# A change to a kernel

A Trainium2 kernel in raw Bass. Each change is traced through the code before it is run; then its result is given, and at the end why.

## The inputs

From the reference program:

~~~python
D_MODEL = 1024
BATCH = 1
SEQ = 128
DEPTH = 1
DEC_BATCH = 1
DEC_SEQ = 512
PAST_LEN = 128
GRID_W = 64
RMS_EPS = 1e-6
S5_WIDTH = D_MODEL // 2
S5_GROUP = 16
S5_GROUPS = S5_WIDTH // S5_GROUP
S5_STATE = 64
HG_HEADS = 4
HG_DK = 128
HG_DV = (D_MODEL // 2) // HG_HEADS
HG_WIDTH = HG_HEADS * HG_DV
HG_KW = HG_HEADS * HG_DK
HG_CHUNK = 64
N_EXPERTS = 16
N_GROUPS = 4
EXPERTS_PER_GROUP = N_EXPERTS // N_GROUPS
TOP_K = 2
D_FF = D_MODEL
MOE_BLOCK = 128
IN_COLS = S5_WIDTH + 3 * HG_KW + 2 * HG_WIDTH + 2 * D_MODEL
IN_SPLITS = (S5_WIDTH, S5_WIDTH + HG_KW, S5_WIDTH + 2 * HG_KW, S5_WIDTH + 3 * HG_KW,
             S5_WIDTH + 3 * HG_KW + HG_WIDTH, S5_WIDTH + 3 * HG_KW + 2 * HG_WIDTH,
             S5_WIDTH + 3 * HG_KW + 2 * HG_WIDTH + D_MODEL)
kernel_name = 'hybrid_s5_hgrn2_moe_diffusion_step'
~~~

The reference program's inputs, by name, type and shape:

~~~text
x_prompt: float32 [1, 128, 1024]
x_sample: float32 [1, 512, 1024]
state_s5_re: float32 [1, 1, 2, 32, 64]
state_s5_im: float32 [1, 1, 2, 32, 64]
state_hg: float32 [1, 1, 2, 4, 128, 128]
c: float32 [1, 1024]
c_ctx: float32 [1024]
w_ada: float32 [1, 1024, 6144]
b_ada: float32 [1, 6144]
norm1_w: float32 [1, 1024]
norm2_w: float32 [1, 1024]
w_in: float32 [1, 1024, 5120]
s5_lam_re: float32 [1, 2, 32, 64]
s5_lam_im: float32 [1, 2, 32, 64]
s5_log_step: float32 [1, 2, 32]
s5_b_re: float32 [1, 32, 64, 16]
s5_b_im: float32 [1, 32, 64, 16]
s5_c_re: float32 [1, 32, 16, 64]
s5_c_im: float32 [1, 32, 16, 64]
s5_d: float32 [1, 32, 16]
s5_w_glu: float32 [1, 512, 512]
s5_b_glu: float32 [1, 512]
hg_lb_logits: float32 [1, 2, 512]
hg_norm_w: float32 [1, 512]
w_br_s5: float32 [1, 512, 1024]
w_br_hg: float32 [1, 512, 1024]
w_out: float32 [1, 1024, 1024]
router_w: float32 [1024, 16]
router_b: float32 [16]
moe_w_gate: float32 [1, 16, 1024, 1024]
moe_w_up: float32 [1, 16, 1024, 1024]
moe_w_down: float32 [1, 16, 1024, 1024]
norm_f_w: float32 [1024]
~~~

## The kernel

This version passes the check below. Parts that the changes do not touch are left out, as marked.

~~~python
import itertools
import numpy as np
import concourse.bass as bass
from concourse import mybir
from contextlib import ExitStack
F32 = mybir.dt.float32
I32 = mybir.dt.int32
U8 = mybir.dt.uint8
ALU = mybir.AluOpType
ACT = mybir.ActivationFunctionType
AX = mybir.AxisListType
P = 128
D = 1024
KD = D // P
# ... lines 15 to 17 left out
HALF = TOK // 2
CH = TOK // P
# ... lines 20 to 32 left out
LEVELS = 7
SMALL_LEVELS = 5
TILE = 32
EXPERTS, EGROUPS, EPG = 16, 4, 4
MB = 64
OVER = (2 * TOK - EXPERTS) // MB
NBLK = EXPERTS + OVER
X_ROWS = (NBLK + 2) * MB
# ... lines 41 to 47 stand in the diff
T_G = (54, 59, 64, 69)
TILES = T_MERGE + 3 * KD
RING = 6
GRP = 4
ADA_LATER = 8
K_STEP = 10
SMALL = {}
_at = 0
# ... lines 56 to 61 left out
SMALL_COLS = _at
CONST = {"ident": (0, 128), "ones": (128, 128), "before": (256, 128), "lower": (384, 16), "eps": (400, 1),
         "select": (402, 2), "ident32": (404, 32)}
CONST_COLS = 448
def hybrid_step(nc, x_t, x_rows, pos_rows, small, const, masks, stream, w_out, norm_f, hg_state, router_w,
                w_gate, w_up, w_down, y_rows, s5_new, hg_new):
    ctx = ExitStack()
    with ctx:
        def sem(name):
            return ctx.enter_context(nc.semaphore(name))
        base = nc.sbuf_base
        base = (base + 63) // 64 * 64
        def at(name, offset, shape, dt=F32):
            return nc.alloc_sbuf_tensor_at(name, shape, dt, offset=base + offset)
# ... lines 76 to 83 left out
        sm = put("small_params", [P, SMALL_COLS])
# ... lines 85 to 105 left out
        ring0 = top[0]
        ring = put("weight_ring", [P, RING, KD, P])
        qs0 = top[0]
# ... lines 109 to 113 left out
        pool0 = top[0]
# ... lines 115 to 123 left out
        end = top[0]
        top[0] = end + 2048
# ... lines 126 to 129 left out
        assert base + end <= nc.sbuf_usable_end, (base + end, nc.sbuf_usable_end)
# ... lines 131 to 133 left out
        rms = at("rms", qs0, [P, 2, HALF])
# ... lines 135 to 140 left out
        ys0 = end - 4 * TOK * 4
        y_s5 = at("y_s5", ys0, [P, 4, TOK])
        qd = [at("q_fwd", pool0, [P, HEADS, TOK]), at("q_bwd", pool0 + 10240, [P, HEADS, TOK])]
        kd = [at("k_fwd", pool0 + 20480, [P, HEADS, TOK]), at("k_bwd", pool0 + 30720, [P, HEADS, TOK])]
        k_sum = at("k_sum", ys0, [P, HEADS, TOK])
        k_both = [at("k_both0", pool0 + 40960, [P, HEADS, TOK]), at("k_both1", pool0 + 61440, [P, HEADS, TOK])]
        q_both = [at("q_both0", pool0 + 51200, [P, HEADS, TOK]), at("q_both1", pool0 + 71680, [P, HEADS, TOK])]
        att = at("att", pool0 + 40960, [P, CH, HEADS, P])
        kd_t = at("kd_t", pool0 + 51200, [P, 4, HEADS, P])
        st = at("hg_states", pool0 + 61440, [P, 2, CH, HEADS, P])
        assert pool0 + 61440 + 20480 <= ys0
        g_hg = at("g_out", qs0, [P, HEADS, TOK])
        o_sq = at("o_squared", pool0 + 30720, [P, 2, HEADS, P])
        orms = at("o_rms", pool0 + 34816, [P, 2, HEADS, P])
        o_sb = at("o_sb", pool0 + 38912, [P, HEADS, P])
        y_hg = at("y_hg", pool0 + 20480, [P, HEADS, TOK])
        merged = at("merged", qs0, [P, KD, TOK])
        gates = at("gates", qs0 + 20480, [P, 2, 2, 2, HALF])
        mtmp = at("merge_tmp", qs0 + 30720, [P, 2, HALF])
        diag = at("row_diag", qs0 + 33280, [P, 2, 512])
        a2_row = at("scale2_row", pool0, [P, 2, D])
        b2_row = at("shift2_row", pool0 + 8192, [P, 2, D])
        wo = at("w_out_sb", pool0 + 30720, [P, KD, D])
        xp = at("x_and_pos", pool0 + 63488, [P, 2, 2, D])
        x2 = at("x2", small_end, [P, CH, D])
        g2_row = at("gate2_row", ring0, [P, 2, D])
# ... lines 167 to 174 stand in the diff
        pick_t = at("last_tokens_t", qs0, [P, 2, CH, P])
        ada_rows = at("ada_rows", end, [P, GRP * P])
        assert base + end + 2048 <= nc.sbuf_usable_end
        ada_rows1 = [at(f"ada_rows1_{i}", pool0 + 2048 * i, [P, GRP * P]) for i in range(4)]
        ada_rows2 = [ada_rows, ada_rows_b]
        rt = at("router_tiles", gone, [P, 24, CH * EXPERTS])
        rcmp = at("router_compare", gone + 24 * 320, [P, 2, CH * EXPERTS * EPG])
        rint = at("router_ints", gone + 24 * 320 + 2560, [P, 80], I32)
        rw_scaled = at("router_w_scaled", end + 4096, [P, 2, KD, 32])
        rw_shift = at("router_w_shift", end + 6144, [P, KD, 2, EXPERTS])
        rbias = at("router_bias", end + 7168, [P, 2, EXPERTS])
        raw = at("router_raw", end + 7296, [P, CH, EXPERTS])
        part = at("router_parts", end + 7616, [P, 2, P])
        assert end + 7616 + 1024 <= top[0]
        rms2 = at("row_rms", gone + 24 * 320 + 2560 + 320, [P, 8 * CH])
        rw = at("router_w_sb", gone + 24 * 320 + 2560 + 512, [P, KD, EXPERTS])
        assert gone + 24 * 320 + 2560 + 512 + 512 <= small_end
        w_slot = [at(f"expert_w{s}", end - s * 4096, [P, KD, P]) for s in range(3 * KF)]
        x_blk = at("x_block", qs0, [P, D])
        x_blk_t = at("x_block_t", qs0 + 4096, [P, KD, MB])
        act_t = at("act_t", qs0 + 6144, [P, KF, MB])
        y_blk = at("y_block", qs0 + 8192, [P, 512])
        silu = at("silu_tmp", qs0 + 10240, [P, 2, MB])
# ... lines 198 to 205 stand in the diff
        ps = ctx.enter_context(nc.psum_tensor("ps", [P, 8, 512], F32))
        def pair(job):
            n = job % 3
            return ps[:, 2 * n:2 * n + 2, 0:HALF]
        def pair_flat(job):
            n = job % 3
            return ps[:, 2 * n:2 * n + 2, :]
        def bank(job):
            return ps[:, 6 + job % 2, :]
        u_dram = nc.dram_tensor("u_scratch", [4, P, BLK, NB], F32, kind="Internal").ap()
        g_dram = nc.dram_tensor("g_scratch", [GROUPS, GC, BLK, NB], F32, kind="Internal").ap()
        x_sorted = nc.dram_tensor("x_sorted", [X_ROWS, D], F32, kind="Internal").ap()
        y_sorted = nc.dram_tensor("y_sorted", [Y_ROWS, D], F32, kind="Internal").ap()
# ... lines 219 to 231 left out
        x_scattered = sem("x_scattered")
        gu_in = [sem(f"gu_in{s}") for s in range(KF)]
        dn_in = [sem(f"dn_in{s}") for s in range(KF)]
        stage_in = [sem(f"stage_in{s}") for s in range(STAGED)]
        stage_full = sem("stage_full")
        slot_free = sem("slot_free")
        slot_filled = sem("slot_filled")
        gate_free = sem("gate_free")
        route_ready = sem("route_ready")
        gu_done = sem("gu_done")
        down_done = sem("down_done")
# ... lines 243 to 247 left out
        act_took = sem("act_took")
# ... lines 249 to 262 left out
        rw_ready = sem("rw_ready")
        raw_logit = sem("raw_logit")
        x_blk_in = sem("x_blk_in")
        y_copied = sem("y_copied")
        xt_done = sem("xt_done")
        y_stored = sem("y_stored")
        y_zeroed = sem("y_zeroed")
        blocks_done = sem("blocks_done")
# ... lines 271 to 276 stand in the diff
        y_last_ready = sem("y_last_ready")
        summed = sem("summed")
        c_ready = sem("c_ready")
        step_ready = sem("step_ready")
        lb_sub = sem("lb_sub")
        lb_exp = sem("lb_exp")
        x_ready = sem("x_ready")
        rms_log = sem("rms_log")
# ... lines 285 to 298 left out
        xt_copied = sem("xt_copied")
# ... lines 300 to 315 left out
        prod_ready = sem("prod_ready")
# ... lines 317 to 328 left out
        def par(name):
            a, m = SMALL[name]
            return sm[:, a:a + m]
# ... lines 332 to 337 left out
        ident, ones = con("ident"), con("ones")
        TOTAL, DEST = NBLK, NBLK + 1
        START = DEST + 2 * CH
        EXPERT = START + EXPERTS
        LAST2 = EXPERT + EXPERTS
        IN_MERGE = 12
        Y_ZERO = (EXPERTS - 2) * MB
        ZEROED = 16 * ((X_ROWS + P - 1) // P + (Y_ROWS - Y_ZERO + P - 1) // P - 2)
        H2_JOBS = "T0 L0 T1 L1 T2 L2 T3 L3 T4 L4".split()
        def h2_job(kind, c):
            return A["h2t"] + H2_JOBS.index(kind + str(c))
# ... lines 349 to 378 left out
        def _(sp):
            sp.dma_start(sm[:, :], small).then_inc(small_in, 16)
# ... lines 381 to 385 left out
            with sp.Fori(1, TILES // RING) as i:
                for s in range(RING):
                    sp.wait_ge(tile_used, i * RING + (s - RING + 1))
                    sp.dma_start(ring[:, s, :, :], stream[bass.ds(i * RING + s, 1), :, :, :]
# ... lines 390 to 399 left out
            sp.wait_ge(tile_used, TILES)
            sp.dma_start(nf_row[:, :], norm_f[0:1, :].partition_broadcast(P)).then_inc(norm_f_in, 16)
            def first_expert(slots):
                for n in slots:
                    f, kind = n // 3, n % 3
                    sp.dma_start(w_slot[n][:, :, :], (w_gate, w_up, w_down)[kind][0, f, :, :, :])\
                        .then_inc(dn_in[f] if kind == 2 else gu_in[f], 16)
# ... lines 407 to 436 stand in the diff
                    if f > staged // 2:
                        sp.wait_ge(gu_done, b * KF + (f + 1))
                    sp.dma_start(w_slot[3 * f][:, :, :], w_gate[bass.ds(e, 1), f, :, :, :]
# ... lines 440 to 456 stand in the diff
            sp.wait_ge(out_done, 16 * CH)
            sp.wait_ge(s5_out, 16)
        def dest(c, j):
            return rint[:, DEST + CH * j + c:DEST + 1 + CH * j + c]
        def toeplitz(eng, which, loaded):
            for s in which:
                lo = (BLK - 1 - s) * GC
# ... lines 464 to 467 left out
        def _(pool):
            steps = [0]
            def done(ins):
                steps[0] += 1
                ins.then_inc(pool_step, 1)
                pool.wait_ge(pool_step, steps[0])
# ... lines 474 to 476 left out
            pool.wait_ge(act_took, A["u"] + 4)
# ... lines 478 to 484 left out
            for r in range(0, X_ROWS, P):
                n = min(P, X_ROWS - r)
                pool.dma_start(x_sorted[r:r + n, :].rearrange("r (h d) -> r h d", h=2), bc(zero[0:n, :], 1, 2))\
# ... lines 488 to 498 left out
            for n in range(4):
                pool.wait_ge(act_took, mid_job("Y", n) + 1)
# ... lines 501 to 512 left out
            for d in range(2):
                pool.dma_start(hg_new[d, :, :, :].rearrange("h d v -> d h v"), st[:, d, SCH, :, :])\
                    .then_inc(hg_out, 16)
            pool.dma_start(rw[:, :, :], router_w).then_inc(rw_in, 16)
            pool.wait_ge(zeroed, ZEROED)
            pool.wait_ge(dest_ready, 1)
            pool.wait_ge(h2_ready, CH)
            for c in range(CH):
# ... lines 521 to 531 stand in the diff
                    f = s // 2
                    pool.wait_ge(stage_in[s], n * 16)
                    pool.sem_inc(stage_full, 1)
                    if s % 2 == 0:
                        pool.wait_ge(gu_done, b * KF + (f + 1))
                        pool.sem_inc(slot_free, 1)
                    nc.gpsimd.tensor_copy(w_slot[3 * f + s % 2][:, :, :].rearrange("p k c -> p (k c)"), stage[s])\
                        .then_inc(slot_filled, 1)
            stored = pool.value_load(rint[0:1, LAST2:LAST2 + 1], min_val=EXPERTS - 2, max_val=NBLK - 2)
            pool.wait_ge(y_stored, stored * 32 + 32)
            pool.sem_inc(blocks_done, 1)
            pool.wait_ge(blocks_done, 1)
            for c in range(CH):
                if c >= 2:
                    pool.wait_ge(got_used, c - 1)
                for j in range(2):
                    pool.indirect_dma_start(out=got[2 * (c % 2) + j], out_offset=None, in_=y_sorted,
                                            in_offset=bass.IndirectOffsetOnAxis(ap=dest(c, j), axis=0))\
                        .then_inc(got_in[c], 16)
        @block.scalar
        def _(act):
            eps = con("eps")
            act.wait_ge(small_in, 16)
# ... lines 555 to 560 left out
            def take(job, out, func, src=None, **kw):
                act.wait_ge(for_act, job + 1)
                nc.scalar.activation(out, pair(job) if src is None else src, func, **kw).then_inc(act_took, 1)
            def take_rows(job, out, count):
                take(job, out[:, 0:count * P], ACT.Copy, pair_flat(job)[:, 0, 0:count * P])
# ... lines 566 to 575 left out
            nc.scalar.activation(rms[:, :, :], pair(A["ss1"]), ACT.Ln, scale=1.0 / D, bias=eps).then_inc(rms_log, 1)
# ... lines 577 to 579 left out
            act.sem_inc(act_took, 1)
# ... lines 581 to 591 left out
            for m in range(4):
                act.wait_ge(for_act, A["u"] + m + 1)
                for a in range(2):
                    last = nc.scalar.activation(u_perm[:, m, :, a * (NB // 2):(a + 1) * (NB // 2)],
                                                pair(A["u"] + m)[:, a, :].rearrange("p (b s) -> p s b", s=BLK), ACT.Copy)
                last.then_inc(act_took, 1)
            act.wait_ge(mask_ready, 1)
            for c in range(CH):
                take(A["v"] + c, v[:, c, :], ACT.Copy, pair_flat(A["v"] + c)[:, 0, :])
            for n in range(8):
                d, ri, half = n // 4, n // 2 % 2, n % 2
                job = A["gt"] + n
                take(job, gt[d][:, ri, 8 * half:8 * half + 8, :].rearrange("p (a i) c -> p a (i c)", a=2), ACT.Copy,
                     pair_flat(job))
            for n in range(8):
# ... lines 607 to 613 left out
                nc.scalar.activation(xh[:, 1:SB, c0:c0 + 8].rearrange("p s (a i) -> p a i s", a=2), one, ACT.Copy)
                nc.scalar.activation(xh[:, SB + 1:NB + 1, c0:c0 + 8].rearrange("p s (a i) -> p a i s", a=2), two,
                                     ACT.Copy).then_inc(act_took, 1)
# ... lines 617 to 638 left out
            def join(level, pieces):
                half = 1 << level
                for p in pieces:
# ... lines 642 to 646 left out
                    nc.scalar.activation(sides(to[level % 2], half)[side], sides(src, half)[side], ACT.Copy)\
                        .then_inc(both_ready, 1)
            def take_keys(d):
                for n in range(4):
# ... lines 651 to 653 left out
                    take(job, kd_t[:, n, :, :].rearrange("p h d -> p (h d)"), ACT.Copy, pair_flat(job)[:, 0, :])
# ... lines 655 to 697 left out
            def rstd_o(*chunks):
# ... lines 699 to 704 left out
                for c in chunks:
                    act.wait_ge(act_took, squares_job(c) + 1)
                    nc.scalar.activation(orms[:, c % 2, :, :], orms[:, c % 2, :, :], ACT.Exp, scale=-0.5)\
                        .then_inc(rstd_ready, 1)
            def take_gate(n):
                take(gate_job(n), gates[:, n // 2 % 2, n % 2, :, :], ACT.Sigmoid)
# ... lines 711 to 726 left out
            def square2(c):
                act.wait_ge(x2_ready, c + 1)
                nc.scalar.activation(h2[:, c, :], x2[:, c, :], ACT.Square, accum_out=rms2[:, c:c + 1])\
                    .then_inc(ss2_sum, 1)
                act.wait_ge(ss2_sum, c + 1)
                nc.scalar.activation(rms2[:, 8 + c:9 + c], rms2[:, c:c + 1], ACT.Sqrt, scale=1.0 / D, bias=eps)\
                    .then_inc(ss2_ready, 1)
            def take_h2(c):
                job = h2_job("T", c)
                act.wait_ge(for_act, job + 1)
                nc.scalar.activation(h2_t[c][:, :, :].rearrange("p (a k) t -> p a k t", a=2),
                                     pair_flat(job).rearrange("p a (k t) -> p a k t", t=P), ACT.Copy)\
                    .then_inc(act_took, 1)
            def take_logit(c):
                job = h2_job("L", c)
                if c >= 2:
                    act.wait_ge(for_dve, wo_job(f"S{c - 2}") + 1)
                take(job, part[:, c % 2, :], ACT.Copy, pair_flat(job)[:, 0, 0:P])
# ... lines 745 to 751 left out
            take_h2(2)
            square2(3)
            take_logit(2)
            take_h2(3)
            take_logit(3)
            square2(4)
            take_h2(4)
            take_logit(4)
# ... lines 760 to 780 stand in the diff
                    act.wait_ge(xt_done, i + 2)
                    copy_x()
                    act.dma_start(x_blk[0:MB, :], x_sorted[bass.ds(i * MB + 2 * MB, MB), :]).then_inc(x_blk_in, 16)
                    take_gates(lambda f: i * KF + (KF + f), range(1))
                    act.wait_ge(y_copied, i + 2)
                    for half in range(2):
                        act.dma_start(y_sorted[bass.ds(i * MB, MB), 512 * half:512 * half + 512],
                                      y_blk[MB * half:MB * half + MB, :]).then_inc(y_stored, 16)
                act.nop()
            for u in range(2):
                take_gates(lambda f: last2 * KF + (u * KF + f), range(1, KF))
                act.wait_ge(xt_done, last2 + (u + 2))
                copy_x()
                act.dma_start(x_blk[0:MB, :], x_sorted[bass.ds(last2 * MB + (u + 2) * MB, MB), :]).then_inc(x_blk_in, 16)
                if u == 0:
                    take_gates(lambda f: last2 * KF + (KF + f), range(1))
            act.wait_ge(x_blk_in, last2 * 16 + 48)
            act.wait_ge(pick_turned, 1)
            turned = pick_t[:, :, :, :].rearrange("p u c t -> p (u c t)")
            nc.scalar.activation(turned[:, 0:512], ps[:, 7, :], ACT.Copy)
            nc.scalar.activation(turned[:, 512:1024], ps[:, 5, :], ACT.Copy)
            nc.scalar.activation(turned[:, 1024:1280], ps[:, 6, 0:256], ACT.Copy).then_inc(pick_taken, 1)
            nc.scalar.activation(rms2[:, 32:33], eps, ACT.Sqrt)
            for c in range(CH):
# ... lines 805 to 808 left out
                nc.scalar.activation(rms2[:, 24 + c:25 + c], rms2[:, 16 + c:17 + c], ACT.Sqrt, scale=1.0 / D, bias=eps)\
                    .then_inc(fss_ready, 1)
        @block.vector
        def _(dve):
            steps = [0]
            vec = nc.vector
            def note(ins):
                steps[0] += 1
                ins.then_inc(dve_step, 1)
            def settle():
                dve.wait_ge(dve_step, steps[0])
            def done(ins):
                note(ins)
                settle()
# ... lines 823 to 833 left out
            def norm2(c):
# ... lines 835 to 837 left out
                done(vec.scalar_tensor_tensor(h2[:, c, :], x2[:, c, :], rms2[:, 8 + c:9 + c], a2_row[:, cv, :],
                                                    ALU.mult, ALU.mult))
                vec.tensor_tensor(h2[:, c, :], h2[:, c, :], b2_row[:, cv, :], ALU.add).then_inc(h2_ready, 1)
# ... lines 841 to 954 left out
            def take_kernels():
                for n in range(4):
# ... lines 957 to 959 left out
                    cols = kc[:, 4 * (n // 2) + n % 2:4 * (n // 2) + n % 2 + 3:2, :]
                    note(vec.tensor_copy(cols[:, :, 0:P], src[:, :, 1, :]))
                    note(vec.tensor_copy(cols[:, :, P:KW], src[:, :, 0, GC:P]))
                    settle()
                    mid = cols[:, :, P - GC:P]
# ... lines 965 to 986 left out
            dve.wait_ge(act_took, A["x"] + 8)
# ... lines 988 to 1012 left out
            dve.wait_ge(act_took, A["ff"] + 4)
            bound_below(0)
            dve.wait_ge(act_took, fb_job(3) + 1)
            bound_below(1)
            def gate_s5(m):
                dve.wait_ge(act_took, mid_job("G", m) + 1)
# ... lines 1019 to 1107 left out
            for m in range(HEADS):
                dve.wait_ge(act_took, q_job(m) + 1)
# ... lines 1110 to 1153 left out
            for j in range(4):
                rows = slice(TILE * j, TILE * j + TILE)
# ... lines 1156 to 1167 left out
            dve.wait_ge(act_took, mid_job("O", 3) + 1)
# ... lines 1169 to 1182 left out
            def make_diag(n):
                src = ROWS[n // 4][1][:, 4 * (n % 2):4 * (n % 2) + 4, n // 2 % 2]
                vec.tensor_tensor(diag[:, n % 2, :].rearrange("p (k t) -> p k t", k=4), bc(ident, 1, 4), bc(src, 2, P),
# ... lines 1186 to 1197 left out
            for m in range(KD):
                for w in range(2):
                    dve.wait_ge(act_took, gate_job(2 * m + w) + 1)
                    for a in range(2):
# ... lines 1202 to 1204 left out
                        took(vec.tensor_tensor(out, bank(job)[:, 0:HALF], gates[:, m % 2, w, a, :], ALU.mult), job)
# ... lines 1206 to 1223 left out
            for c in range(CH):
# ... lines 1225 to 1228 left out
                for half in range(2):
                    job = wo_job(f"W{c}{half}")
                    cols = slice(512 * half, 512 * half + 512)
                    dve.wait_ge(for_dve, job + 1)
                    took(vec.tensor_tensor(x2[:, c, cols], bank(job), g1_row[:, cv, cols], ALU.mult), job)
# ... lines 1234 to 1297 left out
            note(vec.tensor_tensor(pick0[:, :, :], bc(par("count")[:, 0:MB], 1, CH), bc(tile3(N_POS)[:, :, 0], 2, MB),
                                   ALU.is_equal))
            settle()
            vec.tensor_tensor(pick0[:, :, :], pick0[:, :, :], bc(tile3(N_M)[:, :, 0], 2, MB), ALU.mult)\
                .then_inc(pick0_ready, 1)
            cnt, ov, inc, ob, start, after = (rt[:, n, 0:16] for n in (N_CNT, N_OV, N_INC, N_OB, N_START, N_AFTER))
            more = TOK // MB - 1
            over = rcmp[:, 0, 0:EXPERTS * more].rearrange("p (e j) -> p e j", e=EXPERTS)
            done(vec.tensor_scalar(ov, cnt, 1.0 / MB, None, ALU.mult))
            done(vec.tensor_tensor(over, bc(ov, 2, more), bc(par("count")[:, 1:1 + more], 1, EXPERTS), ALU.is_gt))
            done(vec.tensor_reduce(ov, over, AX.X, ALU.add))
            place, key, turn = (rt[:, N_GR, 20 + 16 * j:36 + 16 * j] for j in range(3))
            ids = par("count")[:, 0:EXPERTS]
            sq1, sq2 = (rcmp[:, j, 0:EXPERTS * EXPERTS].rearrange("p (e o) -> p e o", e=EXPERTS) for j in range(2))
            done(vec.scalar_tensor_tensor(key, cnt, float(EXPERTS), ids, ALU.mult, ALU.add))
# ... lines 1313 to 1322 stand in the diff
            done(vec.tensor_tensor(start, ob, place, ALU.add))
            note(vec.scalar_tensor_tensor(after, start, 1.0, ov, ALU.add, ALU.add))
            done(vec.scalar_tensor_tensor(tile3(N_ROW), bc(start, 1, CH), float(MB), tile3(N_POS), ALU.mult, ALU.add))
            big = float(1 << 20)
            done(vec.tensor_scalar(rt[:, N_T1, :], rt[:, N_M, :], -big, big, ALU.mult, ALU.add))
            note(vec.tensor_tensor(rt[:, N_A, :], rt[:, N_ROW, :], rt[:, N_T1, :], ALU.add))
            done(vec.tensor_tensor(rt[:, N_B, :], rt[:, N_ROW, :], rt[:, N_M, :], ALU.mult))
# ... lines 1330 to 1335 left out
            vec.tensor_copy(rint[:, DEST:DEST + 2 * CH], rt[:, N_D5, 0:10]).then_inc(dest_ready, 1)
            own = bc(par("count")[:, 0:NBLK], 2, EXPERTS)
            r1 = rcmp[:, :, :].rearrange("p a n -> p (a n)")[:, 0:NBLK * EXPERTS].rearrange("p (j e) -> p j e", j=NBLK)
            done(vec.tensor_tensor(r1, own, bc(after, 1, NBLK), ALU.is_ge))
            done(vec.tensor_reduce(rt[:, N_T1, 0:NBLK], r1, AX.X, ALU.add))
            note(vec.tensor_copy(rint[:, 0:NBLK], rt[:, N_T1, 0:NBLK]))
            done(vec.tensor_tensor(sq2, bc(ids, 2, EXPERTS), bc(place, 1, EXPERTS), ALU.is_equal))
            done(vec.tensor_tensor(sq1, sq2, bc(start, 1, EXPERTS), ALU.mult))
            note(vec.tensor_reduce(turn, sq1, AX.X, ALU.add))
# ... lines 1345 to 1347 left out
            note(vec.tensor_copy(rint[:, TOTAL:TOTAL + 1], ob[:, 0:1]))
            note(vec.tensor_copy(rint[:, EXPERT:EXPERT + EXPERTS], key))
            done(vec.tensor_scalar(rint[:, START:START + EXPERTS], turn, -1.0, None, ALU.add))
            note(vec.tensor_scalar(rint[:, LAST2:LAST2 + 1], ob[:, 0:1], -2.0, None, ALU.add))
            done(vec.tensor_scalar(rt[:, N_D5, 10:11], ob[:, 0:1], float(-MB), float(2 * MB), ALU.mult, ALU.add))
            vec.nop().then_inc(route_ready, 1)
            slots = bc(par("count")[:, 0:MB], 1, CH)
            hit1, hit2 = (rcmp[:, j, :].rearrange("p (c t) -> p c t", c=CH) for j in range(2))
            def last_places():
                done(vec.tensor_tensor(rt[:, N_A, 0:10], rt[:, N_D5, 0:10],
                                       rt[:, N_D5, 10:11].broadcast_to((P, 10)), ALU.add))
                note(vec.tensor_scalar(rt[:, N_A, 10:20], rt[:, N_A, 0:10], float(-MB), None, ALU.add))
            def last_hits(u):
                settle()
                note(vec.tensor_tensor(hit1, slots, bc(rt[:, N_A, 10 * u:10 * u + 5], 2, MB), ALU.is_equal))
                done(vec.tensor_tensor(hit2, slots, bc(rt[:, N_A, 10 * u + 5:10 * u + 10], 2, MB), ALU.is_equal))
                note(vec.tensor_tensor(hit1, hit1, bc(rt[:, N_GS, 20:25], 2, MB), ALU.mult))
                note(vec.tensor_tensor(hit2, hit2, bc(rt[:, N_GS, 25:30], 2, MB), ALU.mult))
# ... lines 1366 to 1369 left out
            last2 = dve.value_load(rint[0:1, LAST2:LAST2 + 1], min_val=EXPERTS - 2, max_val=NBLK - 2)
            def add_gathered(n):
# ... lines 1372 to 1374 left out
                row = got[2 * (c % 2) + j]
# ... lines 1376 to 1386 left out
            def take_last(u, cv):
                for half in range(2):
                    rows = slice(MB * half, MB * half + MB)
                    last = vec.tensor_tensor(y_last[rows, u, cv, :], ps[rows, 4, :],
                                             g2_row[rows, cv, 512 * half:512 * half + 512], ALU.mult)
                last.then_inc(y_last_ready, 1)
            for f in range(KF):
                dve.wait_ge(silu_ready, f + 1)
                vec.tensor_tensor(act_t[:, f, :], silu[:, f % 2, :], ps[:, 2 + f % 2, 0:MB], ALU.mult)\
                    .then_inc(prod_ready, 1)
# ... lines 1397 to 1408 left out
            dve.wait_ge(down_done, KF)
            dve.wait_ge(y_stored, 32)
            vec.tensor_copy(y_blk[:, :], ps[:, 4, :]).then_inc(y_copied, 1)
            with dve.Fori(1, NBLK) as i:
                with dve.If(i < last2):
                    for f in range(KF):
                        dve.wait_ge(silu_ready, i * KF + f + 1)
                        vec.tensor_tensor(act_t[:, f, :], silu[:, f % 2, :], ps[:, 2 + f % 2, 0:MB], ALU.mult)\
                            .then_inc(prod_ready, 1)
                    dve.wait_ge(down_done, i * KF + KF)
                    dve.wait_ge(y_stored, i * 32 + 32)
                    vec.tensor_copy(y_blk[:, :], ps[:, 4, :]).then_inc(y_copied, 1)
                dve.nop()
            added = [0]
            for u, (beside, behind) in enumerate((((5, 6, 7), 4), (range(KF), 5))):
                for f in range(KF):
                    dve.wait_ge(silu_ready, last2 * KF + (u * KF + f + 1))
                    vec.tensor_tensor(act_t[:, f, :], silu[:, f % 2, :], ps[:, 2 + f % 2, 0:MB], ALU.mult)\
                        .then_inc(prod_ready, 1)
# ... lines 1428 to 1433 left out
                dve.wait_ge(down_done, last2 * KF + (u * KF + KF))
# ... lines 1435 to 1437 left out
                vec.nop().then_inc(y_copied, 1)
            for c in range(CH):
                dve.wait_ge(summed, c + 1)
                vec.tensor_tensor(fin[c][:, :].rearrange("p (a n) -> p a n", a=2), ps[:, 2 * (c % 2):2 * (c % 2) + 2, :],
# ... lines 1442 to 1446 left out
        def _(pe):
            mm = nc.tensor.matmul
            def act_bank(job):
                if job >= 3:
                    pe.wait_ge(act_took, job - 2)
# ... lines 1452 to 1464 left out
            def project(job, t, used=1, by_row=False):
                act_bank(job)
                w = tile(t)
                for k in range(KD):
                    if by_row:
                        pe.wait_ge(h_ready, k + 1)
                    for a in range(2):
                        last = mm(pair(job)[:, a, :], w[:, k, :], h_t[:, k, a * HALF:(a + 1) * HALF],
# ... lines 1473 to 1477 left out
            def half_project(job, t, a, used=1):
                act_bank(job)
                w = tile(t)
                for k in range(KD):
                    last = mm(pair(job)[:, a, :], w[:, k, :], h_t[:, k, a * HALF:(a + 1) * HALF], start=(k == 0),
# ... lines 1483 to 1488 left out
            def ada(job, t0, count):
                act_bank(job)
                for j in range(count):
                    w = tile(t0 + j)
                    for k in range(KD):
                        rows = slice(32 * (k % 4), 32 * (k % 4) + 32)
                        last = mm(pair_flat(job)[rows, 0, j * P:(j + 1) * P], csil[:, k, :], w[:, k, :],
# ... lines 1496 to 1500 left out
            def select(job, raw, rows, j0, count):
                pe.wait_ge(act_took, raw + 1)
                for j in range(count):
                    last = mm(bank(job)[:, 2 * (j0 + j):2 * (j0 + j) + 2], rows[:, j * P:(j + 1) * P],
# ... lines 1505 to 1577 left out
            pe.wait_ge(act_took, A["gt"] + 8)
# ... lines 1579 to 1662 left out
            def tile_products(name, keys, queries):
                for a, (c0, c1) in enumerate(TILE_CHUNKS):
                    job = att_job(name + str(a))
                    dve_bank(job)
                    for n, (c, h) in enumerate(itertools.product(range(c0, c1), range(HEADS))):
                        for j in range(4):
                            rows, cols = slice(TILE * j, TILE * j + TILE), slice(c * P + TILE * j, c * P + TILE * j + TILE)
# ... lines 1670 to 1680 left out
            def across(name, chunks, size):
                for a, (c0, c1) in enumerate(chunks):
                    job = att_job(name + str(a))
                    dve_bank(job)
                    for n, (c, h) in enumerate(itertools.product(range(c0, c1), range(HEADS))):
                        for j in range(P // size):
                            rows = slice(size * j, size * j + size)
                            own = slice(c * P + size * j, c * P + size * j + size)
                            other = slice(c * P + size * (j ^ 1), c * P + size * (j ^ 1) + size)
                            last = mm(bank(job)[rows, size * n:size * n + size], kd[j % 2][:, h, own],
# ... lines 1691 to 1694 left out
            def turn_keys(d):
                pe.wait_ge(piece_ready[d], LEVELS + 1)
                for n, c in enumerate(KV_CHUNKS[d]):
                    job = mid_job("FR"[d], n)
                    act_bank(job)
                    for h in range(HEADS):
                        last = nc.tensor.transpose(pair_flat(job)[:, 0, h * P:(h + 1) * P],
                                                   kd[d][:, h, c * P:(c + 1) * P], ident)
# ... lines 1703 to 1705 left out
            def key_values(d):
                for n, c in enumerate(KV_CHUNKS[d]):
                    job = att_job(("KF", "KB")[d] + str(n))
                    pe.wait_ge(act_took, mid_job("FR"[d], n) + 1)
                    dve_bank(job)
                    for h in range(HEADS):
                        last = mm(bank(job)[:, h * P:(h + 1) * P], kd_t[:, n, h, :], v[:, c, h * P:(h + 1) * P],
# ... lines 1713 to 1730 left out
            pe.wait_ge(act_took, q_job(3) + 1)
            tile_products("D", k_sum, q)
# ... lines 1733 to 1792 left out
            def spread(n):
# ... lines 1794 to 1796 left out
                mm(bank(job), ones, diag[:, n % 2, :], start=True, stop=True).then_inc(for_dve, 1)
            pe.wait_ge(y_s5_ready, 1)
            for m in range(KD):
                for w in range(2):
# ... lines 1801 to 1806 left out
                    for a in range(2):
                        job = br_job(2 * m + w, a)
                        dve_bank(job)
                        for k in range(4):
                            last = mm(bank(job)[:, 0:HALF], br[:, 4 * w + k, :], y[:, k, a * HALF:(a + 1) * HALF],
# ... lines 1812 to 1820 left out
            def turn_h2(c):
                job = h2_job("T", c)
                pe.wait_ge(x2_ready, c + 1)
                act_bank(job)
                for k in range(KD):
                    last = nc.tensor.transpose(pair_flat(job)[:, k // 4, (k % 4) * P:(k % 4 + 1) * P],
                                               x2[:, c, k * P:(k + 1) * P], ident)
                last.then_inc(for_act, 1)
            def logits(c):
                job = h2_job("L", c)
                act_bank(job)
                pe.wait_ge(act_took, h2_job("T", c) + 1)
                cv = 0 if c < SCH else 1
                for kk in range(2):
                    for g in range(4):
                        last = mm(pair_flat(job)[32 * g:32 * g + 32, 0, 0:P], rw_scaled[:, cv, 2 * g + kk, :],
                                  h2_t[c][:, 2 * g + kk, :], start=(kk == 0), stop=(kk == 1))
                last.then_inc(for_act, 1)
            def sums(c):
                job = wo_job(f"S{c}")
                dve_bank(job)
                pe.wait_ge(act_took, h2_job("L", c) + 1)
                mm(bank(job)[:, 0:EXPERTS], part[:, c % 2, :], con("ident32")[:, 0:EXPERTS], start=True, stop=True)\
# ... lines 1844 to 1847 left out
            for k in range(KD):
                last = mm(bank(job)[:, 0:2 * EXPERTS], ones, rw_shift[:, k, :, :].rearrange("p v e -> p (v e)"),
# ... lines 1850 to 1853 left out
            for c in range(CH):
                for half in range(2):
                    job = wo_job(f"W{c}{half}")
                    dve_bank(job)
                    for k in range(KD):
                        last = mm(bank(job), merged[:, k, c * P:(c + 1) * P], wo[:, k, 512 * half:512 * half + 512],
# ... lines 1860 to 1874 left out
            turn_h2(4)
            logits(4)
            sums(4)
            pe.wait_ge(sel_ready, 1)
            job = V["prefix"]
            dve_bank(job)
            mm(bank(job)[:, 0:80], con("before"), rt[:, 5, :], start=True, stop=True)
# ... lines 1882 to 1913 stand in the diff
                        else:
# ... lines 1915 to 1928 stand in the diff
                        if f == KF // 2:
                            transpose_x()
                pe.nop()
            pe.wait_ge(pick_ready, 1)
            pe.wait_ge(xt_copied, blocks + 1)
            pe.nop()
            for n in range(2 * CH):
                last = nc.tensor.transpose(ps[:, (7, 5, 6)[n // 4], (n % 4) * P:(n % 4 + 1) * P],
                                           pick[:, n // CH, n % CH, :, :].rearrange("p a t -> p (a t)"), ident)
            last.then_inc(pick_turned, 1)
            pe.wait_ge(pick_taken, 1)
            def add_last(c, u):
                cv = 0 if c < SCH else 1
                pe.wait_ge(y_last_ready, 2 * u + cv + 1)
                for half in range(2):
                    rows = slice(MB * half, MB * half + MB)
                    last = mm(ps[:, 2 * (c % 2) + half, :], pick_t[rows, u, c, :], y_last[rows, u, cv, :],
# ... lines 1946 to 1971 left out
        half = 1 << l
        masks[:, l] = (s // (2 * half) == t // (2 * half)) & (s // half != t // half)
    return cst, masks
def _positions():
    quarter = D // 4
# ... lines 1977 to 1984 left out
def kernel(**inputs):
# ... lines 1986 to 1997 left out
        at, n = SMALL[name]
# ... lines 1999 to 2034 left out
    def expert_cols(w):
        return np.ascontiguousarray(w.reshape(EXPERTS, KD, P, KF, P).transpose(0, 3, 2, 1, 4))
    ins = {
        "x_t": x_all.T.reshape(KD, P, TOK).transpose(1, 0, 2),
        "x_rows": x_all.reshape(CH, P, D),
        "pos_rows": full.reshape(SCH, P, D),
# ... lines 2041 to 2044 left out
        "w_out": a["w_out"][0].reshape(KD, P, D).transpose(1, 0, 2),
        "norm_f": a["norm_f_w"].reshape(1, D),
        "hg_state": a["state_hg"][0, 0],
        "router_w": a["router_w"].reshape(KD, P, EXPERTS).transpose(1, 0, 2),
        "w_gate": expert_cols(a["moe_w_gate"][0]),
        "w_up": expert_cols(a["moe_w_up"][0]),
        "w_down": a["moe_w_down"][0].reshape(EXPERTS, KF, P, KD, P),
    }
    outs = {"y_rows": (CH, P, D), "s5_new": (P, SLOT), "hg_new": (2, HEADS, P, P)}
# ... lines 2054 to 2063 left out
    y = np.asarray(r.results[0]["out_y_rows"]).reshape(TOK, D)
# ... lines 2065 to 2068 left out
~~~

## The check

Each version is built for the chip and then run in the instruction-level simulator with its race detector on. The run must end, and the outputs must be finite and agree with the reference within bounds. A version can fail by a data race, a semaphore race, a deadlock, NaN or inf, wrong values, a read of memory that it has not written, or a refusal by the build. The simulator fills memory that was never written with NaN and refuses most reads of bytes that still belong to an earlier tile.

## Change 1, to the kernel above

~~~diff
--- before.py
+++ after.py
@@ -41,7 +41,7 @@
 Y_ROWS = NBLK * MB
 DFF = 1024
 KF = DFF // P
-STAGED = 8
+STAGED = 10
 T_ADA1, T_U, T_V, T_FF, T_FB, T_Q, T_MERGE = 0, 16, 20, 24, 28, 32, 74
 T_ADA2 = (36, 41, 46, 50, 55, 60, 65, 70)
 T_GLU = (40, 45)
@@ -167,8 +167,7 @@
         nf_row = at("norm_f_row", ring0 + 8192, [P, D])
         g1_row = at("gate1_row", gone, [P, 2, D])
         h2 = at("h2", qs0 + 20480, [P, CH, D])
-        h2_t = [at(f"h2_t{c}", ring0 + 12288 + 4096 * c if c < 3 else pool0 + 16384 + 4096 * (c - 3), [P, KD, P])
-                for c in range(CH)]
+        h2_t = [at(f"h2_t{c}", ring0 + 12288 + 4096 * (c % 3), [P, KD, P]) for c in range(CH)]
         zero = at("zero", end, [P, 512])
         pick = at("last_tokens", ring0 + 17408, [P, 2, CH, 2, MB])
         pick0 = at("first_tokens", ring0 + 22528, [P, CH, MB])
@@ -198,8 +197,9 @@
         y_last = at("y_last", qs0 + 10752, [P, 2, 2, 512])
         got = [at(f"gathered{i}", qs0 + 20480 + i * 4096, [P, D])[:, :] for i in range(4)]
         b_at = SMALL["b_re"][0]
-        stage = got + [at("staged0", qs0 + 36864, [P, D])[:, :], at("staged1", end + 4096, [P, D])[:, :], sm[:, b_at:b_at + D],
-                 at("staged3", ring0 + 12288, [P, D])[:, :]]
+        y_last_rows = y_last[:, :, :, :].rearrange("p u v n -> p (u v n)")
+        stage = [at("staged0", end + 4096, [P, D])[:, :], sm[:, b_at:b_at + D], at("staged2", ring0 + 12288, [P, D])[:, :],
+                 y_last_rows[:, 0:D], y_last_rows[:, D:2 * D], at("staged5", qs0 + 36864, [P, D])[:, :]] + got
         assert end + 8192 <= top[0] and len(stage) == STAGED and qs0 + 40960 <= end - 23 * 4096
         fin = [at(f"final{i}", pool0 + (10 + i) * 4096, [P, D]) for i in range(CH)]
         fsq = at("final_sq", pool0 + 15 * 4096, [P, D])
@@ -271,6 +271,8 @@
         got_in = [sem(f"got_in{s}") for s in range(CH)]
         pick_ready = sem("pick_ready")
         pick0_ready = sem("pick0_ready")
+        picked0 = sem("picked0")
+        picked0_copied = sem("picked0_copied")
         pick_turned = sem("pick_turned")
         pick_taken = sem("pick_taken")
         got_used = sem("got_used")
@@ -407,30 +409,29 @@
             sp.wait_ge(zeroed, ZEROED)
             sp.wait_ge(y_zeroed, 32)
             first_expert(range(0, 4))
+            first_expert(range(17, 20))
             for c in range(2, CH):
                 sp.wait_ge(x2_ready, c - 1)
                 sp.dma_start(xp[:, c % 2, 0, :], x_rows[c, :, :]).then_inc(xp_in[c % 2], 16)
                 if c < SCH:
                     sp.dma_start(xp[:, c % 2, 1, :], pos_rows[c, :, :]).then_inc(xp_in[c % 2], 16)
             sp.wait_ge(for_dve, wo_job("W41") + 1)
-            first_expert(range(9, 18))
+            first_expert(range(9, 17))
             sp.wait_ge(x2_ready, CH)
             first_expert(range(4, 9))
             sp.wait_ge(h2_ready, CH)
-            first_expert(range(21, 24))
-            sp.wait_ge(act_took, h2_job("L", CH - 1) + 1)
-            first_expert(range(18, 21))
-            sp.wait_ge(x_scattered, 16 * 2 * CH)
-            sp.dma_start(x_blk[0:MB, :], x_sorted[MB:2 * MB, :]).then_inc(x_blk_in, 16)
-            sp.wait_ge(route_ready, 1)
-            sp.wait_ge(xt_done, 1)
+            first_expert(range(20, 24))
             def next_expert(n, staged):
                 b = sp.value_load(rint[0:1, bass.ds(n + START, 1)], min_val=0, max_val=NBLK)
                 e = sp.value_load(rint[0:1, bass.ds(n + EXPERT, 1)], min_val=0, max_val=EXPERTS - 1)
                 for s in range(staged):
                     sp.wait_ge(slot_filled, n * STAGED + (s + 1 - STAGED))
-                    sp.dma_start(stage[s], (w_gate, w_up)[s % 2][bass.ds(e, 1), s // 2, :, :, :]
-                                 .rearrange("a p k c -> p (a k c)")).then_inc(stage_in[s], 16)
+                    load_staged(e, s)
+                load_rest(b, e, staged)
+            def load_staged(e, s):
+                sp.dma_start(stage[s], (w_gate, w_up)[s % 2][bass.ds(e, 1), s // 2, :, :, :]
+                             .rearrange("a p k c -> p (a k c)")).then_inc(stage_in[s], 16)
+            def load_rest(b, e, staged):
                 sp.wait_ge(gu_done, b * KF + (staged // 2 + 1))
                 sp.sem_inc(gate_free, 1)
                 for f in range(staged // 2, KF):
@@ -440,17 +441,30 @@
                                  .rearrange("a p k c -> p (a k) c")).then_inc(gu_in[f], 16)
                     sp.dma_start(w_slot[3 * f + 1][:, :, :], w_up[bass.ds(e, 1), f, :, :, :]
                                  .rearrange("a p k c -> p (a k) c")).then_inc(gu_in[f], 16)
+                if staged == 0:
+                    for f in range(STAGED // 2):
+                        sp.wait_ge(gu_in[f], 64)
+                        sp.sem_inc(slot_filled, 2)
                 for f in range(KF):
                     sp.wait_ge(down_done, b * KF + (f + 1))
                     sp.dma_start(w_slot[3 * f + 2][:, :, :], w_down[bass.ds(e, 1), f, :, :, :]
                                  .rearrange("a p k c -> p (a k) c")).then_inc(dn_in[f], 16)
-            with sp.Fori(1, EXPERTS - 1) as n:
+            sp.wait_ge(act_took, h2_job("L", CH - 1) + 1)
+            sp.wait_ge(route_ready, 1)
+            first_b = sp.value_load(rint[0:1, START + 1:START + 2], min_val=0, max_val=NBLK)
+            second = sp.value_load(rint[0:1, EXPERT + 1:EXPERT + 2], min_val=0, max_val=EXPERTS - 1)
+            for s in range(STAGED - 5):
+                load_staged(second, s)
+            sp.wait_ge(x_scattered, 16 * 2 * CH)
+            sp.wait_ge(xt_done, 1)
+            sp.dma_start(x_blk[0:MB, :], x_sorted[MB:2 * MB, :]).then_inc(x_blk_in, 16)
+            for s in range(STAGED - 5, STAGED):
+                load_staged(second, s)
+            load_rest(first_b, second, STAGED)
+            with sp.Fori(2, EXPERTS - 1) as n:
                 next_expert(n, STAGED)
             with sp.Fori(EXPERTS - 1, EXPERTS) as n:
                 next_expert(n, 0)
-            for f in range(STAGED // 2):
-                sp.wait_ge(gu_in[f], 64)
-                sp.sem_inc(slot_filled, 2)
             for c in range(CH):
                 sp.wait_ge(fin_ready, c + 1)
                 sp.dma_start(y_rows[c, :, :], fin[c][:, :]).then_inc(out_done, 16)
@@ -521,11 +535,9 @@
                 for j in range(2):
                     pool.indirect_dma_start(out=x_sorted, out_offset=bass.IndirectOffsetOnAxis(ap=dest(c, j), axis=0),
                                             in_=h2[:, c, :], in_offset=None).then_inc(x_scattered, 16)
+            pool.sem_inc(y_copied, 1)
+            pool.sem_inc(slot_filled, STAGED)
             pool.wait_ge(route_ready, 1)
-            pool.sem_inc(y_copied, 1)
-            for f in range(STAGED // 2):
-                pool.wait_ge(gu_in[f], 32)
-                pool.sem_inc(slot_filled, 2)
             with pool.Fori(1, EXPERTS - 1) as n:
                 b = pool.value_load(rint[0:1, bass.ds(n + START, 1)], min_val=0, max_val=NBLK)
                 for s in range(STAGED):
@@ -760,21 +772,24 @@
             nc.scalar.activation(rms2[:, 33:34], eps, ACT.Sigmoid)
             act.wait_ge(raw_logit, 1)
             nc.scalar.activation(rt[:, 0, :], raw[:, :, :].rearrange("p c e -> p (c e)"), ACT.Sigmoid).then_inc(logit_in, 1)
-            act.wait_ge(route_ready, 1)
-            last2 = act.value_load(rint[0:1, LAST2:LAST2 + 1], min_val=EXPERTS - 2, max_val=NBLK - 2)
             def copy_x():
                 nc.scalar.activation(x_blk_t[:, :, :].rearrange("p k t -> p (k t)"), ps[:, 6, :], ACT.Copy)\
                     .then_inc(xt_copied, 1)
             act.wait_ge(zeroed, ZEROED)
             act.wait_ge(y_zeroed, 32)
             act.sem_inc(y_stored, 32)
+            act.wait_ge(picked0, 1)
+            nc.scalar.activation(x_blk[:, 0:512], ps[:, 5, :], ACT.Copy).then_inc(picked0_copied, 1)
             act.wait_ge(xt_done, 1)
-            copy_x()
+            nc.scalar.activation(x_blk_t[:, :, :].rearrange("p (g j) t -> p g j t", g=2),
+                                 ps[:, 6, :].rearrange("p (j g t) -> p g j t", j=4, g=2), ACT.Copy).then_inc(xt_copied, 1)
             def take_gates(of, fs):
                 for f in fs:
                     act.wait_ge(gu_done, of(f + 1))
                     nc.scalar.activation(silu[:, f % 2, :], ps[:, f % 2, 0:MB], ACT.Silu).then_inc(silu_ready, 1)
             take_gates(lambda f: f, range(1))
+            act.wait_ge(route_ready, 1)
+            last2 = act.value_load(rint[0:1, LAST2:LAST2 + 1], min_val=EXPERTS - 2, max_val=NBLK - 2)
             with act.Fori(0, NBLK) as i:
                 with act.If(i < last2):
                     take_gates(lambda f: i * KF + f, range(1, KF))
@@ -1313,10 +1328,9 @@
             done(vec.memset(key[:, 0:1], -1.0))
             done(vec.tensor_tensor(sq1, bc(key, 2, EXPERTS), bc(key, 1, EXPERTS), ALU.is_gt))
             done(vec.tensor_reduce(place, sq1, AX.X, ALU.add))
-            note(vec.tensor_scalar(turn, place, -2.0, float(2 * EXPERTS), ALU.mult, ALU.add))
-            done(vec.tensor_scalar(place, place, 2.0, -1.0, ALU.mult, ALU.add))
+            note(vec.tensor_scalar(turn, place, -2.0, float(2 * EXPERTS - 1), ALU.mult, ALU.add))
+            done(vec.tensor_scalar(place, place, 2.0, None, ALU.mult))
             done(vec.tensor_tensor(place, place, turn, ALU.min))
-            done(vec.tensor_scalar(place, place, 0.0, None, ALU.max))
             done(vec.tensor_tensor(sq1, bc(place, 2, EXPERTS), bc(place, 1, EXPERTS), ALU.is_gt))
             done(vec.tensor_tensor(sq1, sq1, bc(ov, 1, EXPERTS), ALU.mult))
             done(vec.tensor_reduce(ob, sq1, AX.X, ALU.add))
@@ -1882,32 +1896,54 @@
             mm(bank(job)[:, 80:160], ones, rt[:, 5, :], start=True, stop=True).then_inc(for_dve, 1)
             pe.wait_ge(h2_ready, CH)
             pe.wait_ge(pick0_ready, 1)
-            for k in range(KD):
-                for c in range(CH):
-                    last = mm(ps[:, 6, k * MB:(k + 1) * MB], h2[:, c, k * P:(k + 1) * P], pick0[:, c, :], start=(c == 0),
-                              stop=(c == CH - 1))
+            pe.wait_ge(act_took, h2_job("L", CH - 1) + 1)
+            for c in range(CH):
+                for g in range(2):
+                    last = mm(ps[MB * g:MB * g + MB, 5, :], pick0[:, c, :], h2[:, c, 512 * g:512 * g + 512],
+                              start=(c == 0), stop=(c == CH - 1))
+            last.then_inc(picked0, 1)
+            pe.wait_ge(picked0_copied, 1)
+            for j in range(4):
+                last = nc.tensor.transpose(ps[:, 6, j * P:(j + 1) * P], x_blk[:, j * P:(j + 1) * P], ident)
             last.then_inc(xt_done, 1)
-            pe.wait_ge(route_ready, 1)
-            blocks = pe.value_load(rint[0:1, TOTAL:TOTAL + 1], min_val=EXPERTS, max_val=NBLK)
             def transpose_x():
                 for k in range(KD):
                     last = nc.tensor.transpose(ps[:, 6, k * MB:(k + 1) * MB], x_blk[0:MB, k * P:(k + 1) * P],
                                                ident[0:MB, 0:MB])
                 last.then_inc(xt_done, 1)
-            with pe.Fori(0, NBLK) as i:
+            def gates(f):
+                for w in range(2):
+                    for k in range(KD):
+                        for g in range(2):
+                            cols = slice(64 * g, 64 * g + 64)
+                            last = mm(ps[cols, 2 * w + f % 2, 0:MB], w_slot[3 * f + w][:, k, cols], x_blk_t[:, k, :],
+                                      start=(k == 0), stop=(k == KD - 1))
+                last.then_inc(gu_done, 1)
+            def down(f):
+                for half in range(2):
+                    last = mm(ps[MB * half:MB * half + MB, 4, :], act_t[:, f, :],
+                              w_slot[3 * f + 2][:, 4 * half:4 * half + 4, :].rearrange("p k c -> p (k c)"),
+                              start=(f == 0), stop=(f == KF - 1))
+                last.then_inc(down_done, 1)
+            pe.wait_ge(xt_copied, 1)
+            for f in range(KF):
+                pe.wait_ge(gu_in[f], 32)
+                if f >= 2:
+                    pe.wait_ge(prod_ready, f - 1)
+                gates(f)
+            for f in range(KF):
+                pe.wait_ge(prod_ready, f + 1)
+                pe.wait_ge(dn_in[f], 16)
+                down(f)
+                if f == KF - 2:
+                    pe.wait_ge(x_blk_in, 16)
+                    transpose_x()
+            pe.wait_ge(route_ready, 1)
+            blocks = pe.value_load(rint[0:1, TOTAL:TOTAL + 1], min_val=EXPERTS, max_val=NBLK)
+            with pe.Fori(1, NBLK) as i:
                 with pe.If(i < blocks):
                     e = pe.value_load(rint[0:1, bass.ds(i, 1)], min_val=0, max_val=EXPERTS - 1)
                     pe.wait_ge(xt_copied, i + 1)
-                    def down(f):
-                        pe.wait_ge(prod_ready, i * KF + f + 1)
-                        pe.wait_ge(dn_in[f], e * 16 + 16)
-                        if f == 0:
-                            pe.wait_ge(y_copied, i + 1)
-                        for half in range(2):
-                            last = mm(ps[MB * half:MB * half + MB, 4, :], act_t[:, f, :],
-                                      w_slot[3 * f + 2][:, 4 * half:4 * half + 4, :].rearrange("p k c -> p (k c)"),
-                                      start=(f == 0), stop=(f == KF - 1))
-                        last.then_inc(down_done, 1)
                     for f in range(KF):
                         if f < STAGED // 2:
                             pe.wait_ge(slot_filled, e * STAGED + (2 * f + 2))
@@ -1915,14 +1951,12 @@
                             pe.wait_ge(gu_in[f], e * 32 + 32)
                         if f >= 2:
                             pe.wait_ge(prod_ready, i * KF + f - 1)
-                        for w in range(2):
-                            for k in range(KD):
-                                for g in range(2):
-                                    cols = slice(64 * g, 64 * g + 64)
-                                    last = mm(ps[cols, 2 * w + f % 2, 0:MB], w_slot[3 * f + w][:, k, cols],
-                                              x_blk_t[:, k, :], start=(k == 0), stop=(k == KD - 1))
-                        last.then_inc(gu_done, 1)
+                        gates(f)
                     for f in range(KF):
+                        pe.wait_ge(prod_ready, i * KF + f + 1)
+                        pe.wait_ge(dn_in[f], e * 16 + 16)
+                        if f == 0:
+                            pe.wait_ge(y_copied, i + 1)
                         if f == KF // 2:
                             pe.wait_ge(x_blk_in, i * 16 + 16)
                         down(f)
~~~

### Trace

1. Hunks, in order.
 - `STAGED` goes from 8 to 10.
 - `h2_t` becomes three slots at `ring0 + 12288 + 4096 * (c % 3)`.
 - `stage` gets ten entries, two of them views of `y_last`; `got` moves last.
 - Semaphores `picked0` and `picked0_copied` are added.
 - SP: `first_expert` ranges are regrouped; the second expert's loads are peeled out of the loop; the `slot_filled` increments move into `load_rest`.
 - Pool: `y_copied` and `slot_filled` are bumped before `route_ready`, with no `gu_in` waits.
 - ACT: `x_blk[:, 0:512]` is copied from bank 5, the first x copy is permuted, and the `route_ready` wait moves down.
 - DVE: new `place` formula.
 - PE: picks go to bank 5, then four transposes to bank 6; block 0 is peeled; the loop runs from 1.

2. `h2_t`. Does `take_h2(3)` overwrite slot 0 while `logits(0)` reads it? ACT waits `for_act` for T3, and `H2_JOBS` puts L0 before T3. Matmuls complete in program order by the Trainium skill's TensorE page, so L0 has finished. T4 over slot 1 follows L1 likewise. `pick0` at ring0+22528 lies inside slot 2, but is written after the routing that needs all logits. Closed.

3. Early slots 17 to 19. Let `end = pool0 + E`. In the old code slots 9 to 17 loaded after W41 only, so slot 17 (from E-69632) had to clear the old `h2_t[4]`, which ended at 24576: E >= 94208. Slot 9 ended at E-32768 and had to avoid `xp` at 63488: E <= 96256. Slot 19 therefore starts at E-77824, between 16384 and 18432, at or above the end of `b2_row` (16384). Slot 17 ends at E-65536, at most 30720, where `wo` begins. The remaining tenant is `y_hg`, 20480 to 30720, read by the branch matmuls. SP has passed `sp.wait_ge(tile_used, TILES)`; the branch tiles are the last users of `y_hg`. The increment lines are left out, but one `br` tile serves both `w`, so its release belongs after the `w = 1` products. Slot 20 (E-81920, in `b2_row`) loads after `h2_ready`, and `h2_t` has left that space. Closed on the printed lines.

4. Stages 0 to 4, loaded after L4 and `route_ready`, before the scatter ends.
 - Stage 0, end+4096 to end+8192: `rw_scaled`, `rw_shift`, `rbias`, `raw` and part of `part`. All are consumed before routing finishes. `zero` occupies only end to end+2048.
 - Stage 1: the small-parameter range loaded before, also after `route_ready` then.
 - Stage 2, ring0+12288 to 16384: slot 0, dead after L4; `nf_row` ends at 12288 and `pick` begins at 17408.
 - Stages 3 and 4: qs0+10752 to 18944. `silu` is 512 bytes ending at 10752; `merged` is dead after W41; `h2` begins at 20480.
 No live tenant is met.

5. Stages 5 to 9 cover `h2`, qs0+20480 to 40960. Its two late readers are the scatter and the pick matmuls. SP waits `x_scattered` 160 and `xt_done` 1, and the transposes carrying `xt_done` come after the picks on PE. Closed.

6. `y_last` against its use as stage. Could `take_last(0, ...)` write while expert 14's stages 3 and 4 are live? The block `last2` belongs to position 14 or 15. Its gates wait `slot_filled` to 150 or beyond, which needs Pool's copies for n = 14, and DVE acts after its `down_done`. No staged load follows n = 14. Closed.

7. `slot_filled` count. Pool adds 10; n = 1..14 adds 140, total 150. For e = 0, PE asks 2f+2 <= 10; block 0 already waited `gu_in[f] >= 32`. For e = 1, f = 4 it asks 20. SP at n = 2, s = 0 asks 20+1-10 = 11, Pool's first copy of n = 1; at s = 9, 20. For n = 15 SP waits `gu_in[f] >= 64`, 32 from expert 0 and 32 from expert 15, then adds 2: PE's 152..160 are met. Can SP's increment precede Pool's last one? SP has issued loads f = 0..7, waiting `gu_done` to b*8+8 first, which needs the 150. Ordered. The down loads follow this increment; PE needs `dn_in` only after gates, so no cycle.

8. `gu_in[5..7]`: 32 per expert, direct, against PE's `e*32+32`. `load_rest` at n = 1 waits `gu_done` first_b*8+6, then 7 and 8: each slot is overwritten after its own gates. If expert 0 has extra blocks, their x rows come from ACT, so SP is not needed meanwhile. No deadlock.

9. `place`. With rank p, min(2p, 31-2p): p = 0 gives 0, 7 gives 14, 8 gives min(16,15) = 15, 9 gives 13, 15 gives 1. This is a permutation of 0..15 with expert 0 first, so the removed clamp at 0 is not missed.

10. Pick layout. Bank 5 row 64g+t holds `h2[t, 512g+n]`. Transpose j puts feature 512g+128j+p at column j*128+g*64+t, so k = 4g+j. ACT reads `(j g t) -> p g j t` and writes `(g j) t`: k = 4g+j. Correct. The two accumulation groups in bank 5 interleave over c; are the `first_mm` flags harmful? They lie on partitions 0 to 63 and 64 to 127, different quadrants; the PSUM page calls those independent. These transposes do not accumulate, so four in bank 6 are harmless.

11. Banks. Bank 5 belongs to the `pair` jobs; the new `act_took` wait for L4 covers them, and banks 0 to 4 for block 0. Bank 6: DVE has passed the prefix by `pick0_ready`. ACT reads bank 5 after `picked0`; bank 5 returns only at the end. Bank 6 is rewritten in block 0 after `xt_copied >= 1`.

12. `x_blk`. ACT writes all 128 rows, 512 columns, before the transposes read them (`picked0_copied`). SP's DMA to rows 0..63 waits `xt_done >= 1`. `transpose_x` waits `x_blk_in >= 16`, and that DMA fills all 1024 columns. `x_blk_t` is rewritten after `xt_done >= 2`, which follows block 0's gates on PE.

13. `y_copied`. Pool's 1 and DVE's first 1 are no longer strictly ordered, since PE's wait for 1 at block 0 is gone. Is a wait met by the wrong one? The next waits, ACT's `i + 2` = 2 and PE's `i + 1` = 2, need both, and DVE's second copy waits `y_stored` 64, behind ACT's wait. At a middle block, i = 5, PE asks 6 = 1 + 5. Closed. Bank 4 at block 0 is free through L4.

14. Deadlock at block 0: after `down(6)` PE waits for `x_blk_in`, needing `route_ready`, `x_scattered`, `xt_done` 1; none depends on `down(7)`. ACT takes gates 1..7 before waiting `xt_done` 2, so products keep coming. Its moved `route_ready` wait still precedes `last2`.

15. Remaining: four more semaphores; the total cannot be formed. SBUF does not grow. Forecast: no fault is established. The riskiest accesses are the early slots 17 to 19, closed by `tile_used` at `TILES`, and the `y_last` staging, closed by `slot_filled` 150. A pass is expected.

Verdict before the run: it passes the check (chance of passing: 79 in 100).

### Result

The version failed with a data race.

~~~text
RaceCondition: Single-core race (core 0)
WRITE(gathered0_179) without proper synchronization with prior op READ(gathered0_179) which is Pool instruction #266, but this WRITE is only synchronized with Pool instructions through #261. The current op is SDMA packets on SWDGE queue 0 (qPoolDynamic) engines 0,1,2,3,4,5,6,7,8,9,10,11,12,13,14,15 (#123 on engine 0).
Prior Instruction I-951 :  PL TensorCopy out=[dt.float32@expert_w9_158_set:[[1024, 128], [1, 1024]]] in=[dt.float32@gathered0_179_set:[[1024, 128], [1, 1024]]]  update:S[slot_filled]++1
Current Instruction I-985 :  PL DMACopy out=[dt.float32@gathered0_179_set:[[1024, 128], [1, 1024]]] in=[dt.float32@y_sorted_set:[[1024, 2240], [1, 1024]], dt.int32@router_ints_141_set+36:[[80, 128], [1, 1]], R[Pool_last_index_983]] queue=qPoolDynamic mode=Copy oob_is_err=True cce_op=AluOpType.bypass single_packet=False ant_dge_precooked=False  update:S[got_in0]+=16
~~~

## Trying a fix

The first gather writes `got[0]`, gathered0, unordered after Pool #266, the copy from it into `w_slot[9]`. `got` now follows six stages, so this is copy s = 6; #261 is then s = 1. Pool's last wait, `y_stored` at `stored * 32 + 32`, covers blocks below `last2`. Before the store of block `last2 - 1`, ACT takes gate 0 of `last2`. If position 14 starts at `last2`, that gate asks only for copies s = 0 and 1. Moving `got` from stages 0..3 to 6..9 leaves `got[0]` outside those two copies; the new `place` also puts rank 7, not 9, at position 14, with likely fewer blocks. The repair must order all gathers after Pool's copies. One wait for 10 + 14 * 10 = 150 on `slot_filled` does it, for all four `got` buffers, whatever the routing.

~~~diff
--- before.py
+++ after.py
@@ -551,4 +551,5 @@
                         .then_inc(slot_filled, 1)
             stored = pool.value_load(rint[0:1, LAST2:LAST2 + 1], min_val=EXPERTS - 2, max_val=NBLK - 2)
+            pool.wait_ge(slot_filled, STAGED * (EXPERTS - 1))
             pool.wait_ge(y_stored, stored * 32 + 32)
             pool.sem_inc(blocks_done, 1)
~~~

The wait for 150 completes every staged copy before any gather, and depends only on Pool's own increments, so it adds no deadlock cycle. SP's ten later increments follow `gu_done` at `b * KF + 8` of position 14, whose gates needed 150; they are ordered after the counted ones. No space or semaphore is added. The remaining risk is a fault in the final gathers, `take_last` or the last sums, which the stopped run may have hidden. Chance of passing: 86 in 100.

The patched version passed the check.

The run confirms that waiting for 150 on `slot_filled` closes the race and bares no second fault; it was not run on a chip. The patch cures the fault. It orders slightly more than the buffers need: the gathers at c = 0 now also wait for copies s = 8 and 9. "Pool's last wait, `y_stored`" is false: `pool.wait_ge(blocks_done, 1)` follows it, but proves no copy. The part of the new `place` was not tested alone.

## Why change 1 failed

The gather is a DMA that overwrites the source of a Pool copy, and no wait or explicit drain before it proves that copy complete; the Trainium skill's GPSIMD page says that an instruction's completion gates whatever waits on its semaphore and does not hold back the next Pool instruction.

Before the change `got[0]` and `got[1]` were stages 0 and 1, which gate 0 of `last2` covered at 14*8 + 2 = 114. `got[2]` and `got[3]` had no such cover from that gate; a second block at position 14 would have given it.

The trace in hindsight. Steps 5 and 6 missed it. Step 5 called the scatter and the pick matmuls the region's "two late readers", and closed only the entry of staged data into it. Step 6 asked whether `y_last` could be rewritten while staged, but never asked it of `got`, the other buffer with a second life.

The printed order shows the gap: the n = 14 copies, then `y_stored` for `last2 - 1`, then the gathers, with c = 0 and 1 exempt from `got_used`. Step 7 counted `slot_filled` to 150 for PE and SP, but not for Pool's own gathers.

Step 9 checked that the new `place` is a permutation, and not that it changes which expert stands at position 14. Which block layout protected `got[2]` and `got[3]` before is not shown by the printed lines.

Step 8 also slips, without harm: if expert 0 has a second block, that block's x rows come from SP's own load of `x_sorted[MB:2 * MB, :]`, not from ACT; SP issues it before `load_rest`, so the conclusion stands.

Step 15's "no fault is established" falls with this.

To carry over. When a list of staging buffers that are reused later is reordered, count which copies the later writer's waits prove complete, down to each buffer's index. A Pool copy whose source a later Pool-queued DMA overwrites needs a wait or an explicit drain that proves the copy complete, such as a wait on its own completion semaphore.
